# A change to a kernel

A Trainium2 kernel in raw Bass. Each change is traced through the code before it is run; then its result is given, and at the end why.

## The inputs

From the reference program:

~~~python
D_MODEL = 1024
BATCH = 1
SEQ = 512
DEPTH = 2
N_META = 16
BLOCK_Q = 128
MIX_WIDTH = D_MODEL // 2
V_HEAD_DIM = 64
MLA_HEADS = MIX_WIDTH // V_HEAD_DIM
QK_NOPE_DIM = 64
QK_ROPE_DIM = 32
QK_HEAD_DIM = QK_NOPE_DIM + QK_ROPE_DIM
Q_LORA_RANK = 3 * D_MODEL // 8
KV_LORA_RANK = D_MODEL // 4
ROPE_BASE = 10000.0
CONV_WIDTH = MIX_WIDTH
CONV_K = 3
S5_WIDTH = MIX_WIDTH
S5_GROUP = 16
S5_GROUPS = S5_WIDTH // S5_GROUP
S5_STATE = 64
N_BRANCH = 3
D_FF = 128 * ((8 * D_MODEL // 3 + 127) // 128)
ALPHA = (2.0 * DEPTH) ** 0.25
BETA = (8.0 * DEPTH) ** -0.25
LN_EPS = 1e-5
RMS_EPS = 1e-6
IN_SPLITS = (Q_LORA_RANK, KV_LORA_RANK, QK_ROPE_DIM, CONV_WIDTH, CONV_WIDTH, CONV_WIDTH, S5_WIDTH, N_BRANCH * D_MODEL)
D_IN = sum(IN_SPLITS)
kernel_name = "hybrid_mla_shortconv_s5_deepnorm_macaron"
~~~

The reference program's inputs, by name, type and shape:

~~~text
x: float32 [1, 512, 1024]
meta: float32 [16, 1024]
ffn1_w_gate: float32 [2, 1024, 2816]
ffn1_w_up: float32 [2, 1024, 2816]
ffn1_w_down: float32 [2, 2816, 1024]
ln1_g: float32 [2, 1024]
ln1_b: float32 [2, 1024]
w_in: float32 [2, 1024, 5792]
mla_q_norm_g: float32 [2, 384]
mla_w_uq: float32 [2, 384, 768]
mla_kv_norm_g: float32 [2, 256]
mla_w_ukv: float32 [2, 256, 1024]
mla_w_o: float32 [2, 512, 1024]
conv_w: float32 [2, 3, 512]
conv_b: float32 [2, 512]
conv_w_out: float32 [2, 512, 1024]
s5_a_re: float32 [2, 32, 64]
s5_a_im: float32 [2, 32, 64]
s5_log_dt: float32 [2, 32]
s5_b_re: float32 [2, 32, 64, 16]
s5_b_im: float32 [2, 32, 64, 16]
s5_c_re: float32 [2, 32, 16, 64]
s5_c_im: float32 [2, 32, 16, 64]
s5_d: float32 [2, 32, 16]
s5_w_glu: float32 [2, 512, 512]
s5_b_glu: float32 [2, 512]
s5_w_out: float32 [2, 512, 1024]
w_o: float32 [2, 1024, 1024]
ln2_g: float32 [2, 1024]
ln2_b: float32 [2, 1024]
ffn2_w_gate: float32 [2, 1024, 2816]
ffn2_w_up: float32 [2, 1024, 2816]
ffn2_w_down: float32 [2, 2816, 1024]
ln3_g: float32 [2, 1024]
ln3_b: float32 [2, 1024]
~~~

## The kernel

This version passes the check below. Parts that the changes do not touch are left out, as marked.

~~~python
import numpy as np
import concourse.bass as bass
from concourse import mybir
from contextlib import ExitStack
P = 128
D_MODEL, SEQ, DEPTH, N_META = 1024, 512, 2, 16
L = SEQ + N_META
HALF = L // 2
TB = 3
SUM_AT = 272
MIX = D_MODEL // 2
HEADS, NOPE, ROPE, VDIM = 8, 64, 32, 64
QKD = NOPE + ROPE
QR, KVR = 3 * D_MODEL // 8, D_MODEL // 4
CONV_K = 3
GROUP, GROUPS, STATE = 16, 32, 64
# ... lines 17 to 20 left out
TC = 8
NC = L // TC
HC = NC // 2
PAIRS = GROUPS // 2
KT = [(i * P, min(P, L - i * P)) for i in range((L + P - 1) // P)]
NQ = len(KT)
# ... lines 27 to 33 left out
C_XBAR = C_KR + ROPE
C_B = C_XBAR + MIX
C_C = C_B + MIX
C_U = C_C + MIX
C_G = C_U + MIX
KR_AT = 64
SLOTS = 4
# ... lines 41 to 46 stand in the diff
PARTS_OF = [[(0, 8), (8, 8), (16, 6)], [(0, 6), (6, 8), (14, 8)]]
LAST = 2
FIRST_CROSSED = 2
FORMS = 7
WHOLE = KD // 2
FFN_TAKES = LAST * KD + WHOLE
TAKES = 2 * FFN_TAKES + WHOLE
HALF_BANK = [(0, 2, 1, 3), (0, 2, 0, 2)]
V_BANK = [4, 5, 2, 3, 0]
WARM = 30
forms_at = lambda part, q: 1 if (part, q) == (0, 1) else 0
ups_at = lambda part, q: (0 if (part, q) == (0, 1) else FORMS, FORMS + 1)
# ... lines 59 to 65 stand in the diff
    for part, (f0, nf) in enumerate(PARTS_OF[w]):
        for q in range(nf // 2):
            at_, whats = base + len(cols), crossed_in(w, part, q)
            GROUPS_AT[w, part, q] = at_
            for what in whats:
                UNIT_AT[w, part, q, what] = at_ + (FORMS * what if len(whats) == 2 else forms_at(part, q))
                UNITS.append((w, part, q, what))
# ... lines 73 to 76 left out
            elif whats:
# ... lines 78 to 89 left out
B_GLU = B_V + 2
B_HEAD = B_GLU + MT
B_MERGE = B_HEAD + 4 * HEADS
B_WO = B_MERGE + 4 * KD
B_FFN2 = B_WO + KD
F2_COLS = ffn_columns(1, B_FFN2)
N_CROSS = len(UNITS)
# ... lines 97 to 110 stand in the diff
HALF_SLOT = 4 * P
def lay_ring():
    owner = [h // 2 - SLOTS for h in range(2 * SLOTS)]
    at_, free, pos = [], [], 0
    for g in range(DEPTH * CH):
        n = 1 if g % CH in IS_FORM else 2
        pos += (g % CH in SKIP_HALF)
# ... lines 118 to 124 left out
    assert at_[:CH] == at_[CH:]
    return [h * HALF_SLOT for h in at_[:CH]], free
# ... lines 127 to 138 left out
PC_N = 77
# ... lines 140 to 152 left out
EVERY, OWN = Span(0, TB), Span(N_META, 2)
def stream(l):
    return OWN if l == DEPTH - 1 else EVERY
def norm_span(n):
    return OWN if n >= 3 * DEPTH - 2 else EVERY
class Steps:
# ... lines 159 to 172 left out
    def leave(self, times):
        assert self.n - self.start == self.size, (self.n, self.start, self.size)
        self.n = self.start + self.size * times
        self.it = None
    def close(self):
        assert self.n == self.per_layer, (self.n, self.per_layer)
def build(nc, t):
# ... lines 180 to 183 left out
    with ctx:
        UNIT = L * 4
# ... lines 186 to 197 left out
        xh, _ = new("x_hi", [P, KD, L], f32r)
# ... lines 199 to 201 left out
        w_raw, _ = new("w_raw", [P, RAW, 8 * P])
        w_hi, _ = new("w_hi", [P, SLOTS * 8 * P], f32r)
        w_lo, _ = new("w_lo", [P, SLOTS * 8 * P], f32r)
# ... lines 205 to 216 left out
        ident, _ = new("ident", [P, P])
        ones, _ = new("ones", [P, P])
        ones_hi, _ = new("ones_hi", [P, P], f32r)
        mask, _ = new("mask", [P, P])
        rope, _ = new("rope_sine", [P, L])
        rope_sin, _ = new("rope_sine", [P, L])
        par, _ = new("par", [P, PC_N])
        s5lam, _ = new("s5_lambda", [P, 2, PAIRS])
        s5cf, _ = new("s5_coef", [P, 2, PAIRS])
        turn, _ = new("s5_turn", [P, 2, PAIRS])
        decay, _ = new("s5_decay", [P, PAIRS])
        bbar, _ = new("s5_bbar", [P, 2, PAIRS * GROUP])
        same_row, _ = new("s5_same_row", [P, GROUP])
        skip, _ = new("s5_skip", [P, MT, GROUP])
        kr, _ = new("k_rope", [P, L])
        minus_half, _ = new("minus_half", [P, 1])
        tok_mean, _ = new("token_mean", [P, 2, TB])
        tok_root, _ = new("token_root", [P, 2, TB])
        tok_tmp, _ = new("token_tmp", [P, 2, TB])
        small, _ = new("softmax_cols", [P, 4, 2 * NQ])
        assert top[0] <= base + ARENA_WORDS * 4, top[0]
        end = lambda words: U(52) - 4 * words
        cl_at = end(2 * PAIRS * TC * GROUP)
        lfT_at = U(28)
        lfS_at = lfT_at + 4 * 2 * PAIRS * P
        kc_at = lfS_at + 4 * TC * MT * NC
        assert max(lfS_at + 4 * 2 * PAIRS * GROUP * TC, kc_at + 4 * PAIRS * P) <= cl_at
# ... lines 244 to 247 left out
        cl = at("s5_out", [P, 2, PAIRS, TC, GROUP], f32, cl_at)
        lfS = at("s5_in_states", [P, 2, PAIRS, GROUP, TC], f32, lfS_at)
        lfT = at("s5_in", [P, 2, PAIRS, P], f32, lfT_at)
        turns = [at(n, [P, PAIRS, NC], f32, U(k)) for n, k in (("s5_turns_re", 24), ("s5_turns_im", 26))]
        ug = at("s5_u", [P, TC, MT, NC], f32, U(0))
        X = at("s5_state", [P, 2, PAIRS, NC], f32, U(4))
        u8 = at("s5_u_stacked", [P, 8, MT, NC], f32, lfS_at)
        Kc = at("s5_kernels", [P, PAIRS // 2, TC * GROUP], f32, kc_at)
# ... lines 256 to 267 left out
        T = at("s5_toeplitz", [P, 2, PAIRS, TC * GROUP], f32, lfT_at)
# ... lines 269 to 286 left out
        s5p = at("s5_params", [P, 12, PAIRS], f32, stat_off + UNIT)
        tmp = at("s5_tmp", [P, 4, 512], f32, stat_off)
        turned_hi = at("turned_hi", [P, 4, KD // 2, HALF], f32r, U(24))
        turned_lo = at("turned_lo", [P, 4, KD // 2, HALF], f32r, U(32))
        turned_raw = at("turned_raw", [P, 4, KD // 2, HALF], f32, U(32))
        w_pair = at("w_pair", [P, 2, 2, 8 * P], f32, U(40))
        w_sum = at("w_sum", [P, 4, HALF_SLOT], f32, U(48))
        kept = at("crossed_first", [P, HALF], f32, stat_off)
        part_sum = [at(f"crossed_sum{n}", [P, HALF], f32, stat_off + o) for n, o in enumerate((UNIT // 2, 2 * UNIT))]
        beside = [kr[:, 0:HALF_SLOT], *(stat[:, k, 0:HALF_SLOT] for k in (3, 4))]
# ... lines 297 to 303 stand in the diff
            g, k = IS_FORM[c]
            g += l * N_CROSS
            wp, (s1, s2, s3, s4) = w_pair[:, g % 2], sums_of(g)
            return (s1, wp[:, 0, 0:HALF_SLOT], s2, s3, wp[:, 0, HALF_SLOT:8 * P], wp[:, 1, HALF_SLOT:8 * P], s4)[k]
        ghf, yhf, ohf, shf, mhf = (v.bitcast(f32) for v in (gh, yh, oh, sh, mh))
        kvh3, kvl3 = (v[:, 0:2 * L].rearrange("p (k t) -> p k t", k=2) for v in (kvh, kvl))
        ps = ctx.enter_context(nc.psum_tensor("ps", [P, 8, 512], f32))
        apart = lambda k, sp=EVERY: ps[:, 2 * k:2 * k + 2, 0:sp.half]
        def pair(k, sp=EVERY):
# ... lines 313 to 330 left out
        def unit_split(g):
            return g // N_CROSS * CH + UNIT_AT[UNITS[g % N_CROSS]] + (FORMS + RAW)
        def span_of(l, w):
            return stream(l) if w else EVERY
# ... lines 335 to 345 left out
        par_in, s5p_in, b_in, c_in = sem("par_in"), sem("s5p_in"), sem("b_in"), sem("c_in")
        dve_step, passed = sem("dve_step"), sem("passed")
        silu_done, hid_done = sem("silu_done"), sem("hid_done")
        z_taken, ln_sums, ln_stat = sem("z_taken"), sem("ln_sums"), sem("ln_stat")
        ln_square = sem("ln_square")
        ln_mean, ln_var, ln_scaled, ln_hi = sem("ln_mean"), sem("ln_var"), sem("ln_scaled"), sem("ln_hi")
        ln_wide = sem("ln_wide")
        dt_done, trig_in, trig_done, s5_half = sem("dt_done"), sem("trig_in"), sem("trig_done"), sem("s5_half")
# ... lines 354 to 395 left out
        def turn_back(eng, l, steps):
            eng.wait_ge(y_out, (l + 1) * 2 * 16)
            by_step = y_there.rearrange("(s h) q m c -> s q h (m c)", s=TC)
# ... lines 399 to 401 left out
        def _(sp):
# ... lines 403 to 430 left out
            def toeplitz(l, n):
# ... lines 432 to 435 left out
                own = slice(q2 * PAIRS // 2, (q2 + 1) * PAIRS // 2)
                for s in range(TC):
                    sp.dma_start(T[s::TC, x, own, s * GROUP:TC * GROUP],
                                 Kc[32 * n:32 * n + GROUP, :, 0:(TC - s) * GROUP]).then_inc(t_in, 16)
            def load_pair(l, n):
                w, part, q, what = UNITS[n]
                names = ("ffn2_w_gate", "ffn2_w_up") if w else ("ffn1_w_gate", "ffn1_w_up")
                f, g = PARTS_OF[w][part][0] + 2 * q, l * N_CROSS + n
                if n in (FFN2_UNIT, FFN2_UNIT + 1):
                    wait_apart(sp, chunk_done, done_at(l, B_WO + KD - 1))
                elif g >= 2:
                    wait_apart(sp, w_split, unit_split(g - 2))
                for j in range(2):
                    sp.dma_start(w_pair[:, g % 2, j].rearrange("p (k m) -> p k m", k=KD),
                                 rows(t[names[what]], l, 0, KD, (f + j) * P, P)).then_inc(pair_loaded[g % 2], 16)
            def ffn(l, w, wg, wu, wd):
                for part, (f0, nf) in enumerate(PARTS_OF[w]):
                    for q in range(nf // 2):
                        c, whats = GROUPS_AT[w, part, q], crossed_in(w, part, q)
                        if not whats:
# ... lines 456 to 458 left out
                            if part == 0 and crossed_in(w, part, q + 1):
                                load_pair(l, UNITS.index((w, part, q + 1, 0)))
                            continue
                        for what in whats:
                            n = UNITS.index((w, part, q, what))
                            if n + 1 < N_CROSS and UNITS[n + 1][0] == w:
# ... lines 465 to 518 left out
        def _(pool):
# ... lines 520 to 565 left out
        def _(pe):
# ... lines 567 to 578 left out
            def product(out, c, k0, hi, lo, n_tiles, first, last, m=P, at=0, split=None, halves=(0, 1), behind=(),
                        sp=EVERY):
                for n, (w, x) in enumerate(((w_hi, hi), (w_hi, lo), (w_lo, hi))):
                    if 0 < n <= len(behind):
                        behind[n - 1]()
                    if n == 2 and split is not None:
                        split_ready(*split)
                    for k in range(n_tiles):
                        wk = held(w, c, (at + k) * m, (at + k + 1) * m)
                        for dst, tokens in columns(out[0:m], sp, halves):
                            ins = nc.tensor.matmul(dst, wk, x[:, k0 + k, tokens],
# ... lines 590 to 605 stand in the diff
                            if k == 0 and n == 2:
                                split_ready(l, c + j)
                            for dst, tokens in columns(out, sp, halves):
                                ins = nc.tensor.matmul(dst, held(w, c + j, k * P, (k + 1) * P),
                                                       x[:, k, tokens],
                                                       start=k == 0 and n == 0, stop=k == nk - 1 and n == 2)
                        if k == nk - 1 and 1 in halves:
                            ins.then_inc(chunk_done, 1)
                for j, out in enumerate(outs if rests_last else ()):
                    split_ready(l, c + j)
                    for k in range(nk):
                        for dst, tokens in columns(out, sp, halves):
                            nc.tensor.matmul(dst, held(w_lo, c + j, k * P, (k + 1) * P),
                                             hi[:, k, tokens], start=False, stop=k == nk - 1)
            def first_products(l, c, x0, n):
# ... lines 621 to 627 stand in the diff
                rounded(l, c + 3)
                product(pair(3, sp), c + 3, 0, xh, xl, KD, True, True, split=(l, c + 3), halves=(0,), sp=sp)
                by_tiles(l, [pair(0, sp), pair(1, sp)], c, xh, xl, x_ready[1], x0, halves=(1,), sp=sp)
                for j in (2, 3):
                    product(pair(j, sp), c + j, 0, xh, xl, KD, True, True, halves=(1,), sp=sp).then_inc(chunk_done, 1)
            def sum_over_features(src, out, sp=EVERY, by=ones):
                for h in range(2):
# ... lines 635 to 642 left out
            def layer_norm_sums(n, h):
                pe.wait_ge(ln_sums, n * 3 + (h + 3))
                sp = norm_span(n)
                for src, bank in ((stat[:, 1], 4 + h), (stat[:, 2], 6 + h)):
                    for j in range(sp.blocks):
                        t0 = sp.halves[h].start + j * sp.tok
                        ins = nc.tensor.matmul(ps[0:sp.tok, bank, SUM_AT + j:SUM_AT + j + 1], src[:, t0:t0 + sp.tok],
                                               ones[:, 0:1], start=True, stop=True)
                    ins.then_inc(ln_stat, 1)
# ... lines 652 to 664 left out
            def last_tiles(l, which, c, hi, lo, nk):
# ... lines 666 to 668 left out
                for h in range(2):
                    for d in range(WHOLE, KD):
# ... lines 671 to 686 left out
                        if h == 1 and d == WHOLE:
                            layer_norm_sums(n, 0)
                        if h == 1 and d == WHOLE + 1:
                            spread_root(n, 0)
            def crossed(l, unit, banks, free):
                c, g, w = UNIT_AT[unit], l * N_CROSS + UNITS.index(unit), unit[0]
# ... lines 693 to 696 left out
                own = lambda k, cols: [v[:, k, cols] for v in (xh, xl)]
                def form(n, bank, xs, start):
                    rounded(l, c + n)
                    for i, (wx, x) in enumerate(((w_hi, xs[0]), (w_hi, xs[1]), (w_lo, xs[0]))):
                        if i == 2:
                            split_ready(l, c + n)
                        for k in range(KD // 2):
                            ins = nc.tensor.matmul(ps[:, banks + bank, 0:sp.half], held(wx, c + n, k * P, (k + 1) * P), x[:, k],
                                                   start=start and i == 0 and k == 0,
                                                   stop=i == 2 and k == KD // 2 - 1, skip_group_check=True)
# ... lines 707 to 710 left out
                form(1, 0, own(low, first), True)
# ... lines 712 to 719 left out
                form(4, 0, own(high, first), False)
# ... lines 721 to 724 left out
                form(6, 1, own(high, second), False)
            def crossed_group(l, w, part, q, a, t0):
# ... lines 727 to 743 left out
                elif after_regular:
# ... lines 745 to 750 left out
                elif after_regular:
# ... lines 752 to 869 left out
            def conv(l):
                for n in range(3 * MT):
# ... lines 872 to 875 left out
                    elif n == 1:
                        pe.wait_ge(kr_taken, l + 1)
                    elif n < 4:
# ... lines 879 to 886 left out
            def s5_kernels(l):
# ... lines 888 to 891 left out
                for q2, x, g in where:
                    out = ps[at_row(q2, x):at_row(q2, x) + GROUP, g, :].rearrange("p (m k) -> p m k", m=MT)
                    qg = 2 * (2 * q2 + x) + g
                    nc.tensor.matmul(out[:, :, 0:GROUP], ident[:, GROUP * qg:GROUP * (qg + 1)], skip[:], start=True,
                                     stop=False, skip_group_check=True)
                for m in range(MT):
                    for ri in range(2):
                        for q2, x, g in where:
                            p, r = 4 * m + 2 * q2 + x, slice(64 * g, 64 * g + 64)
                            ins = nc.tensor.matmul(ps[at_row(q2, x):at_row(q2, x) + GROUP, g, m * P:(m + 1) * P],
                                                   bbar[r, ri, p * GROUP:(p + 1) * GROUP],
                                                   cl[r, ri, p].rearrange("p s h -> p (s h)"),
                                                   start=False, stop=ri == 1, skip_group_check=True)
                ins.then_inc(k_ready, 1)
            def s5_outputs(l):
                pe.wait_ge(t_in, (l + 1) * 4 * TC * 16)
                for m in range(MT):
# ... lines 909 to 913 left out
                    for g in range(2):
                        for q in range(4):
                            for t in range(2):
                                nc.tensor.matmul(ps[64 * t:64 * t + 64, a + g, q * NC:(q + 1) * NC],
                                                 T[:, q % 2, (q // 2 * 2 + g) * MT + m, 64 * t:64 * t + 64], u8[:, 2 * q + g, m],
                                                 start=q == 0, stop=False, skip_group_check=True)
                    pe.wait_ge(scan_back, l * MT + (m + 1))
                    for q in range(4):
                        p = 4 * m + q
                        for ri in range(2):
                            for t in range(2):
                                for g in range(2):
                                    r = slice(64 * g, 64 * g + 64)
                                    ins = nc.tensor.matmul(
                                        ps[64 * t:64 * t + 64, a + g, q * NC:(q + 1) * NC],
                                        cl[r, ri, p, 4 * t:4 * t + 4].rearrange("p s h -> p (s h)"), X[r, ri, p, :],
                                        start=False, stop=ri == 1, skip_group_check=True)
# ... lines 931 to 956 left out
            def heads(l):
# ... lines 958 to 1008 left out
                def values_ready(h0, b, tiles, last):
# ... lines 1010 to 1013 left out
                    elif last:
# ... lines 1015 to 1019 left out
                def values_sum(i, h0, b, blocks):
                    for k, part in blocks:
# ... lines 1022 to 1025 left out
                        ins = nc.tensor.matmul(
                            ps[64 * part:64 * part + 64, o_bank(i, b, part), q0 - first:end - first],
                            vb[0:nk, b, k, :], PT[0:nk, k, q0:end],
                            start=k == 0, stop=stop, skip_group_check=True)
# ... lines 1030 to 1129 left out
            for n in range(WARM):
                nc.tensor.matmul(ps[:, 7, 0:P], ones[:], ones[:], start=True, stop=True)
# ... lines 1132 to 1141 left out
            layer_norm_sums(3 * DEPTH - 1, 1)
# ... lines 1143 to 1145 left out
        def _(act):
            def ACTV(out, in_, f=ACT.Copy, **kw):
                return nc.scalar.activation(out, in_, f, **kw)
            def round_ahead(l, c, per4=0, i=None, times=1):
# ... lines 1150 to 1157 left out
                assert FREE_AFTER[l * CH + c] == l * CH + c - SLOTS
# ... lines 1159 to 1163 left out
                ACTV(held(w_hi, c, 0, n), w_raw[:, raw_of(c), 0:n]).then_inc(w_rounded, 1)
            def round_at(l, c):
                for n in ROUND_AT.get(l * CH + c, ()):
                    k, wait = n - l * CH, FREE_AFTER[n] + 1 + SLOTS
                    assert k < CH
# ... lines 1169 to 1172 left out
                    else:
                        g, f = IS_FORM[k]
                        g += l * N_CROSS
                        act.wait_ge(pair_loaded[g % 2], (g // 2 + 1) * 32)
                        if f in SUM_FORM:
                            act.wait_ge(sum_made, 4 * g + (SUM_FORM.index(f) + 1))
                        src = form_of(l, k)
                    ACTV(held(w_hi, k), src).then_inc(w_rounded, 1)
            def square(l, which, k, h=None):
# ... lines 1182 to 1189 left out
                if k == 0:
                    ins = ACTV(apart(3, sp), two(z[:, k, cols]), ACT.Square)
                else:
                    ins = ACTV(stat[:, 3 + k % 2, cols], z[:, k, cols], ACT.Square)
                ins.then_inc(ln_square, 1)
            def norm_tile(l, which, k, h):
# ... lines 1196 to 1201 left out
                if h == 0:
                    ACTV(xh[:, k, sp.halves[0]], ps[:, 1 + 2 * (k % 2), 0:sp.half], ACT.Identity,
                         bias=par[:, col:col + 1]).then_inc(ln_hi, 1)
                    return
                ACTV(z[:, k, sp.halves[1]], z[:, k, sp.halves[1]], ACT.Identity, bias=par[:, col:col + 1]).then_inc(ln_out[1], 1)
# ... lines 1207 to 1209 left out
                ACTV(xh[:, k, sp.halves[1]], z[:, k, sp.halves[1]]).then_inc(ln_hi, 1)
            def norm_out(l, which, k):
                col = PC_LN + which * 16 + 8 + k
                sp = norm_span(l * 3 + which)
                if which == 2:
# ... lines 1215 to 1218 left out
                    ACTV(z[:, k, sp.halves[0]], ps[:, 1 + 2 * (k % 2), 0:sp.half], ACT.Identity,
# ... lines 1220 to 1241 left out
            def ffn(l, w):
                sp, turned_0 = span_of(l, w), (2 * l + w) * 4
                tiles_0 = (2 * l + w) * NF
                def silu(f, src, scale):
                    ACTV(two(glf[:, f, sp.all]), src, ACT.Silu, scale=scale).then_inc(silu_done, 1)
                def round_turned(n):
                    act.wait_ge(turned_made, turned_0 + (n + 1))
                    cols = slice(0, sp.half)
                    ACTV(turned_hi[:, n, :, cols], turned_raw[:, n, :, cols],
                         scale=-1.0 if n == 1 else 1.0).then_inc(turned_hi_done, 1)
                def round_hidden(part, f):
                    for j in range(2):
                        act.wait_ge(hid_made, l * len(HID_AT) + (HID_AT[w, part, f + j] + 1))
                        ACTV(two(gh[:, f + j, sp.all]), apart(2 + j, sp)).then_inc(hid_rounded, 1)
                def copy_block(n, k):
                    g = l * N_CROSS + n
                    if n not in BESIDE:
                        return
                    _, part, q, what = UNITS[n]
                    if k == 0:
                        act.wait_ge(pair_loaded[g % 2], (g // 2 + 1) * 32)
                        done = tiles_0 + PARTS_OF[w][part][0] + 2 * q + 2
                        act.wait_ge(*((hid_done, done) if what else (silu_done, done)))
                    j, h = ((1, 0), (0, 0), (0, 1))[k]
                    ACTV(copy_bank(g, k), w_pair[:, g % 2, j, h * HALF_SLOT:(h + 1) * HALF_SLOT]).then_inc(block_copied, 1)
                def unit(part, q, what):
                    at_ = (w, part, q, what)
                    n = UNITS.index(at_)
                    c, g = UNIT_AT[at_], l * N_CROSS + n
                    def keep():
# ... lines 1272 to 1274 left out
                        ACTV(kept[:, 0:sp.half], ps[:, 4 * what, 0:sp.half]).then_inc(first_kept, 1)
# ... lines 1276 to 1283 left out
                    if what == 0:
                        if q and (w, part, q - 1, 1) in UNITS:
# ... lines 1286 to 1291 left out
                    if what:
# ... lines 1293 to 1296 left out
                        round_at(l, c + k)
                    if what == 0:
                        act.wait_ge(crossed_step, 5 * g + 5)
                def first_group():
                    c = GROUPS_AT[w, 0, 0]
                    if w:
                        round_turned(0)
                        round_turned(1)
# ... lines 1305 to 1322 stand in the diff
                    round_turned(3)
                    round_at(l, c + 3)
                def regular_group(part, q):
                    for j in range(2):
                        c = GROUPS_AT[0, part, q] + 2 * j
                        round_at(l, c)
                        act.wait_ge(chunk_done, done_at(l, c))
# ... lines 1330 to 1336 left out
                for part, (f0, nf) in enumerate(PARTS_OF[w]):
# ... lines 1338 to 1349 left out
                            unit(part, q, 1)
                        else:
                            for k in range(forms_at(part, q) + FORMS, FORMS + 2):
                                round_at(l, c + k)
                    if len(crossed_in(w, part, nf // 2 - 1)) == 2:
                        round_hidden(part, nf - 2)
                    bd = DOWN_AT[w][part]
# ... lines 1357 to 1362 stand in the diff
                                for g in range(2):
                                    r = slice(64 * g, 64 * g + 64)
                                    act.dma_start(cl[r, :, :, 0].rearrange("p k q h -> p (k q) h"),
                                                  own_c[ds(l, 1), r, :, :, g].rearrange("a p k q h -> (a p) (k q) h")).then_inc(c_in, 16)
                layer_norm(l, 2 * w, bd)
            def take_turned(l, n):
                act.wait_ge(lf_turned, l * 8 + (n + 1))
                ACTV(lfT[:, n % 2, 4 * (n // 2):4 * (n // 2) + 4],
                     ps[:, TURN_BANK[n], :].rearrange("p (q n) -> p q n", q=4)).then_inc(lf_taken, 1)
            def take_kernels(l):
                act.wait_ge(k_ready, l + 1)
                for n in range(4):
                    r = slice(32 * n, 32 * n + GROUP)
                    ACTV(Kc[r].rearrange("p (g m) k -> p g (m k)", g=2), ps[r, 0:2, :]).then_inc(k_taken, 1)
# ... lines 1377 to 1387 left out
            ACTV(tok_tmp[:, 0, 0:1], ones[:, 0:1], ACT.Silu).then_inc(table_set, 1)
# ... lines 1389 to 1395 left out
            for l in range(DEPTH):
# ... lines 1397 to 1399 left out
                act.dma_start(par[:], t["par"][ds(l, 1)].rearrange("a p c -> (a p) c")).then_inc(par_in, 16)
                act.dma_start(s5p[:, 0:3], t["s5_par"][ds(l, 1)].rearrange("a p k c -> (a p) k c")).then_inc(s5p_in, 16)
                act.dma_start(bbar[:], t["s5_b_own"][ds(l, 1)].rearrange("a p k c -> (a p) k c")).then_inc(b_in, 16)
                ffn(l, 0)
                for n in range(N_M1):
                    c = B_M1 + n
                    if n == MT:
                        wait_apart(act, m1_taken, l * (N_M1 - 1) + (MT + 4))
                        for qg in range(8):
                            act.dma_start(u8[:, qg].rearrange("p m c -> p (m c)"),
                                          ug[GROUP * qg:GROUP * (qg + 1)].rearrange("h s m c -> h s (m c)")
# ... lines 1411 to 1419 left out
                    if n < MT:
                        for h in range(2):
                            out = ug[:, :, n, h * HC:(h + 1) * HC]
                            ins = ACTV(out, src[:, h].rearrange("p (c s) -> p s c", s=TC))
                        ins.then_inc(m1_taken, 1)
                    elif n < MT + 3:
                        ACTV(two(cqf[:, n - MT]), src).then_inc(m1_taken, 1)
                    else:
                        ACTV(two(kvf[:, n - MT - 3]), src).then_inc(m1_taken, 1)
                act.wait_ge(rms_taken, l + 1)
                ACTV(stat[:, 3:5], stat[:, 3:5], ACT.Sqrt).then_inc(rms_sd, 1)
                for n in range(3 * MT):
                    round_ahead(l, B_CONV + n)
                    if n == 9:
                        for m in range(MT):
                            act.wait_ge(y_ready, l * MT + (m + 1))
                            a = 2 + 2 * (m % 2)
                            ACTV(u8[:, :, m].rearrange("p (q g) c -> p g q c", g=2),
# ... lines 1438 to 1445 left out
                for b in range(2):
                    for r0 in (NOPE, NOPE + ROPE):
                        ins = ACTV(kT[r0:r0 + ROPE, b], kr[NOPE:QKD])
# ... lines 1449 to 1451 left out
                for k in range(NQ):
                    act.wait_ge(v_done, l * NQ + (k + 1))
                    ACTV(V[:, k], ps[:, V_BANK[k], :]).then_inc(v_taken, 1)
                for m in range(MT):
# ... lines 1456 to 1461 left out
                    ACTV(two(stat[:, m]), pair(MT - 1 - m), ACT.Sigmoid,
                         bias=par[:, PC_GB + m:PC_GB + m + 1]).then_inc(glu_sig, 1)
                def take_q(i, b):
                    c = B_HEAD + 4 * b
                    act.wait_ge(chunk_done, done_at(l, c) + i * 8)
                    ACTV(two(qT[0:NOPE, b]), pair(q_pair(i, b))[0:NOPE]).then_inc(q_copied, 1)
                def take_k(i):
                    act.wait_ge(chunk_done, done_at(l, B_HEAD + 1) + i * 8)
                    for b in range(2):
                        ACTV(two(kT[0:NOPE, b]), pair(k_pair(i))[NOPE * b:NOPE * (b + 1)]).then_inc(k_copied, 1)
                def take_v(i, b):
                    ACTV(vb[:, b], V[:, :, ds((i * 2 + b) * VDIM, VDIM)]).then_inc(vb_done, 1)
                def take_gate(i, b):
                    act.wait_ge(chunk_done, done_at(l, B_HEAD + 4 * b + 2) + i * 8)
                    act.wait_ge(conv_mul, l * HEADS + i * 2 + b)
                    ACTV(two(stat[:, 0, stream(l).all]), pair(own_pair(i, b), stream(l)), ACT.Tanh,
                         scale=0.5).then_inc(conv_sig, 1)
                def exps(i, b, j):
# ... lines 1480 to 1486 left out
                    ACTV(dst, src, ACT.Exp, scale=QKD ** -0.5, bias=small[0:nq, 1, col:col + 1],
                         accum_out=small[0:nq, 2, col:col + 1]).then_inc(p_exp, 1)
                def copy_t(i, b, j):
# ... lines 1490 to 1492 left out
                    if j:
                        ACTV(PT[:, 0:j, q0:q0 + P], ps[:, bank, 0:j * P].rearrange("p (k q) -> p k q", q=P))
                    w = min(nq, 32)
                    ACTV(PT[0:EDGE, j, j * P:j * P + EDGE], edge(b, j)[:, w - EDGE:w]).then_inc(pt_done, 1)
                def take_o(i, b):
                    wait_apart(act, pv_done, 2 * (l * HEADS) + i * 4 + 2 * (b + 1))
                    for part in range(2):
                        first, end = PV_AT[part:part + 2]
                        ins = ACTV(olf[64 * b:64 * b + 64, ds(i, 1), first:end].rearrange("p a t -> p (a t)"),
# ... lines 1502 to 1548 left out
                with act.Fori(0, KD // 2) as i:
                    for n in range(4):
# ... lines 1551 to 1554 left out
                        ACTV(two(stat[:, n % 2, stream(l).all]), pair(2 * (n % 2), stream(l)), ACT.Tanh, scale=0.5).then_inc(gate_sig, 1)
# ... lines 1556 to 1559 left out
        def _(dve):
# ... lines 1561 to 1568 left out
            def layer_norm(l, which, st, scale, bd):
# ... lines 1570 to 1572 left out
                def take(k):
                    dve.wait_ge(chunk_done, done_at(l, bd + k))
                    ins = stt(two(z[:, k, sp.all]), pair(k % 2, sp), scale, two(z[:, k, sp.all]), MUL, ADD)
# ... lines 1576 to 1581 left out
                def take_half(k, h):
# ... lines 1583 to 1587 left out
                    ins = stt(z[:, k, cols], ps[:, HALF_BANK[h][k - WHOLE], 0:sp.half], scale, z[:, k, cols], MUL, ADD)
# ... lines 1589 to 1622 left out
                def tail(h):
# ... lines 1624 to 1634 left out
                    if h and which == 1:
                        dve.wait_ge(x_ready[0], (n + 2) * KD)
                        own = sp.halves[0]
                        st.done(tt(z[:, :, own], xhf[:, :, own], xlf[:, :, own], ADD))
# ... lines 1639 to 1678 left out
            def ffn(l, w, st):
# ... lines 1680 to 1697 left out
                def add_weights(m, which=range(4)):
                    g = l * N_CROSS + m
                    wp, s = w_pair[:, g % 2], sums_of(g)
                    a11, a12, a21, a22 = (wp[:, j, h * HALF_SLOT:(h + 1) * HALF_SLOT] for j in range(2) for h in range(2))
                    dve.wait_ge(pair_loaded[g % 2], (g // 2 + 1) * 32)
                    for k in which:
                        before = m - 1 if k == 0 else m - 2
                        if before >= (FFN2_UNIT if w else 0):
                            dve.wait_ge(w_split, l * CH + UNIT_AT[UNITS[before]] + (SUM_FORM[k] + 1 + RAW))
# ... lines 1707 to 1715 left out
                def combine(at_, steps=range(5)):
                    c, g, what = UNIT_AT[at_], l * N_CROSS + UNITS.index(at_), at_[3]
                    bank = lambda k: ps[:, 4 * what + k, 0:sp.half]
                    own, u2, u3 = (v[:, 0:sp.half] for v in (kept, *part_sum))
                    dve.wait_ge(first_kept, g + 1)
                    for k in steps:
                        out, a, b, form = ((u2, own, bank(3), 2), (u3, u2, bank(2), 3), (bank(3), u3, bank(1), 3),
# ... lines 1723 to 1735 left out
                def first_groups():
                    c = GROUPS_AT[w, 0, 0]
                    turn_inputs()
                    if w:
                        turned_rest(0)
                        add_weights(FFN2_UNIT, (0, 1))
                        turned_rest(1)
                        hidden(0, 0, c + 1, 1)
                        add_weights(FFN2_UNIT, (2,))
                        turned_rest(2)
# ... lines 1746 to 1760 stand in the diff
                        hidden(part, 2 * q + j, GROUPS_AT[0, part, q] + (2 * j + 1), 2 * j + 1)
                        for k in OUT_STEPS[2 * q + j]:
                            out_step(l, k, st)
                        if 2 * q + j == PARTS_OF[0][part][1] - 2:
                            layer_norm_shift(sp)
                for part, (f0, nf) in enumerate(PARTS_OF[w]):
                    bd = DOWN_AT[w][part]
                    t0 = takes_at(l, 2 * w, part)
                    for q in range(nf // 2):
                        c, f, whats = GROUPS_AT[w, part, q], 2 * q, crossed_in(w, part, q)
                        if part == 0 and not whats:
                            if q == 0:
# ... lines 1773 to 1778 stand in the diff
                        if len(whats) == 1:
                            combine(gate, range(3))
                            if q == 1:
                                hidden(part, 1, GROUPS_AT[w, 0, 0] + 3, 3)
                            combine(gate, (3, 4))
                            add_weights(m + 1)
                            hidden(part, f, c + ups_at(part, q)[0], 2)
                            hidden(part, f + 1, c + ups_at(part, q)[1], 3)
                            continue
                        if q and (w, part, q - 1, 1) in UNITS:
# ... lines 1789 to 1807 left out
                        combine(up_unit)
                        make_hidden(part, f)
                        rest_hidden(part, f)
                        if m + 2 < N_CROSS and UNITS[m + 2][0] == w:
                            add_weights(m + 2)
                    if part == LAST:
                        break
                    for d in range(KD):
# ... lines 1816 to 1825 stand in the diff
                q = s5_q
                dve.wait_ge(dt_done, l + 1)
                tt(q(3), q(2), q(0), MUL)
                st.done(tt(q(4), q(2), q(1), MUL))
                st.done(ts(q(5), q(4), TWO_PI_INV, ROUND, MUL, ADD))
                st.done(ts(q(5), q(5), ROUND, None, SUB))
                for c in (PI_A, PI_B, PI_C):
                    st.done(stt(q(4), q(5), -c, q(4), MUL, ADD))
                ts(q(4), q(4), SIN_MAX, -SIN_MAX, ALU.min, ALU.max).then_inc(trig_in, 1)
            def s5_turn(l, st):
                q = s5_q
                dve.wait_ge(trig_done, l + 1)
                st.done(tt(q(7), q(7), q(7), MUL))
                st.done(ts(q(7), q(7), -2.0, 1.0, MUL, ADD))
                tt(s5lam[:, 0], q(3), q(7), MUL)
                tt(s5lam[:, 1], q(3), q(6), MUL)
                mag, re, im = q(3), q(7), q(6)
                for k in range(3):
                    tt(q(8), re, re, MUL)
                    tt(q(9), im, im, MUL)
                    st.done(tt(q(10), re, im, MUL))
                    re, im, up = turn[:, 0], turn[:, 1], decay[:]
                    tt(up, mag, mag, MUL)
                    tt(re, q(8), q(9), SUB)
                    st.done(ts(im, q(10), 2.0, None, MUL))
                    mag = up
            def s5_coefficients(l, st):
                q, re, im = s5_q, turn[:, 0], turn[:, 1]
                tt(q(8), re, re, MUL)
                st.done(tt(q(9), im, im, MUL))
                dve.wait_ge(par_in, l * 16 + 16)
                tt(skip[:], same_row[:].unsqueeze(1).to_broadcast([P, MT, GROUP]),
                   par[:, PC_D:PC_D + MT].unsqueeze(2).to_broadcast([P, MT, GROUP]), MUL).then_inc(skip_made, 1)
                st.done(tt(q(8), q(8), q(9), ADD))
                st.done(ts(q(8), q(8), -0.5, 1.5, MUL, ADD))
                tt(re, re, q(8), MUL)
                st.done(tt(im, im, q(8), MUL))
                tt(q(5), q(0), q(0), MUL)
                st.done(tt(q(8), q(1), q(1), MUL))
                st.done(tt(q(5), q(5), q(8), ADD))
                nc.vector.reciprocal(q(5), q(5))
                st.done(ts(q(8), s5lam[:, 0], -1.0, None, ADD))
                tt(q(3), q(8), q(0), MUL)
                tt(q(4), s5lam[:, 1], q(1), MUL)
                tt(q(6), s5lam[:, 1], q(0), MUL)
                st.done(tt(q(7), q(8), q(1), MUL))
                tt(q(3), q(3), q(4), ADD)
                st.done(tt(q(6), q(6), q(7), SUB))
                tt(s5cf[:, 0], q(3), q(5), MUL)
                tt(s5cf[:, 1], q(6), q(5), MUL)
                st.done(ts(q(11), q(8), 1.0, None, MUL))
                dve.wait_ge(b_in, l * 16 + 16)
            def cmul(st, out, ar, ai, br, bi, n):
                p4 = [tmp[:, k, 0:PAIRS * n].rearrange("p (q h) -> p q h", q=PAIRS) for k in range(4)]
                tt(p4[0], ar, br, MUL)
                tt(p4[1], ai, bi, MUL)
                tt(p4[2], ar, bi, MUL)
                st.done(tt(p4[3], ai, br, MUL))
                flat = len(out[0].shape) == 2
                f = (lambda ap: ap.rearrange("p q h -> p (q h)")) if flat else (lambda ap: ap)
                tt(out[0], f(p4[0]), f(p4[1]), SUB)
                st.done(tt(out[1], f(p4[2]), f(p4[3]), ADD))
# ... lines 1888 to 1898 stand in the diff
                if j == TC - 1:
                    dve.sem_inc(lf_ready, 1)
            def turn_step(l, d, st):
                wr, wi = turns
                if d == 0:
                    dve.memset(wr[:, :, 0:1], 1.0)
                    dve.memset(wi[:, :, 0:1], 0.0)
# ... lines 1906 to 1912 left out
                cmul(st, [v[:, :, k + 1:k + 1 + w] for v in turns], wk[0], wk[1], wr[:, :, 1:1 + w],
                     wi[:, :, 1:1 + w], w)
            def out_step(l, j, st):
# ... lines 1916 to 1918 left out
                lr, li = (s5lam[:, n].unsqueeze(2).to_broadcast([P, PAIRS, GROUP]) for n in range(2))
                br, bi = (cl[:, n, :, j - 1] for n in range(2))
                p4 = [by_pair(tmp[:, k, 0:PAIRS * GROUP]) for k in range(4)]
# ... lines 1922 to 1926 left out
                if j == TC - 1:
# ... lines 1928 to 2015 left out
            def s5_outputs(l, st):
                dve.wait_ge(y_back, (l + 1) * 16 * 8)
                tok = lambda ap: ap.rearrange("p (c s) -> p c s", s=TC)
# ... lines 2019 to 2022 left out
            def gated(l, m):
                tok = lambda ap: ap.rearrange("p (c s) -> p c s", s=TC)
# ... lines 2025 to 2027 left out
            def heads(l, st):
                scale = QKD ** -0.5
# ... lines 2030 to 2034 left out
                def row_max(i, b, j):
# ... lines 2036 to 2044 left out
                    ts(small[0:nq, 1, col:col + 1], small[0:nq, 0, col:col + 1], -scale, None,
# ... lines 2046 to 2121 left out
            dve.memset(ones[:], 1.0).then_inc(ones_set, 1)
            dve.wait_ge(ones_set, 1)
            ts(ones_hi[:], ones[:], 1.0, None, MUL).then_inc(ones_set, 1)
# ... lines 2125 to 2135 left out
            nc.vector.tensor_reduce(same_row[:], ident[:].rearrange("p (b h) -> p h b", h=GROUP), AX.X,
                                    ALU.add).then_inc(ones_set, 1)
            dve.wait_ge(ones_set, 3)
            for l in range(DEPTH):
                st = Steps(dve, dve_step, l, DVE_STEPS)
# ... lines 2141 to 2161 left out
                latent_tiles(l, 0, st)
                conv_tile(l, 3, st)
                s5_outputs(l, st)
                heads(l, st)
                split_branches(l, st)
                merge(l, st)
                layer_norm_shift(stream(l))
# ... lines 2169 to 2175 stand in the diff
    a = {n: np.ascontiguousarray(inp[n]) for n in _WEIGHTS}
    a["x_T"] = np.ascontiguousarray(np.concatenate([inp["meta"], inp["x"][0]], 0).T)
    tiles = lambda v: v.reshape(DEPTH, -1, P).transpose(0, 2, 1)
    cols = []
    for n in ("ln1", "ln2", "ln3"):
        cols += [tiles(inp[n + "_g"]), tiles(inp[n + "_b"])]
    cols += [tiles(inp["mla_q_norm_g"]), tiles(inp["mla_kv_norm_g"])]
# ... lines 2183 to 2190 left out
    def b_states(v):
        v = v.reshape(DEPTH, PAIRS, 2, STATE, GROUP)
        out = np.zeros((DEPTH, 2, STATE, PAIRS, 2, GROUP), v.dtype)
        for g in range(2):
            out[:, g, :, :, g] = v[:, :, g].transpose(0, 2, 1, 3)
        return out.reshape(DEPTH, P, PAIRS * 2 * GROUP)
    def b_own(v):
        return v.reshape(DEPTH, PAIRS, 2, STATE, GROUP).transpose(0, 2, 3, 1, 4).reshape(DEPTH, P, PAIRS * GROUP)
# ... lines 2199 to 2221 left out
~~~

## The check

Each version is built for the chip and then run in the instruction-level simulator with its race detector on. The run must end, and the outputs must be finite and agree with the reference within bounds. A version can fail by a data race, a semaphore race, a deadlock, NaN or inf, wrong values, a read of memory that it has not written, or a refusal by the build. The simulator fills memory that was never written with NaN and refuses most reads of bytes that still belong to an earlier tile.

## Change 1, to the kernel above

~~~diff
--- before.py
+++ after.py
@@ -41,6 +41,9 @@
 RAW = 2
 STATES_AT = 8
 TURN_BANK = [0, 1, 0, 1, 4, 5, 4, 5]
+FILLER = [(4, 8), (0, 7), (0, 10)]
+PARAMETERS = (1, 3, 4)
+IN_BESIDE = 6
 OUT_STEPS = [(1, 2), (3, 4), (5, 6), (7,), (), ()]
 TAKE_WITH = {(0, 0): (), (0, 1): (), (1, 0): (0, 1), (1, 1): (2, 3, 4, 5), (2, 0): (6, 7), (2, 1): ()}
 AHEAD = SLOTS - 1
@@ -59,7 +62,7 @@
 GROUPS_AT, UNIT_AT, DOWN_AT, UNITS, HID_AT = {}, {}, [[], []], [], {}
 def crossed_in(w, part, q):
     if w:
-        return () if (part, q) == (0, 0) else (0, 1) if part else (0,)
+        return () if (part, q) == (0, 0) else (0,) if (part, q) == (0, 1) else (0, 1)
     return () if part == LAST or (part == 0 and q < FIRST_CROSSED) else (0, 1)
 def ffn_columns(w, base):
     cols = []
@@ -97,14 +100,14 @@
 FFN2_UNIT = next(n for n, unit in enumerate(UNITS) if unit[0] == 1)
 BESIDE = [n for n, (w, part, q, what) in enumerate(UNITS)
           if len(crossed_in(w, part, q)) == 2 and (what or (w, part, q - 1, 1) in UNITS)]
-assert N_CROSS % 2 == 0 and FFN2_UNIT % 2 == 0
 CH = B_FFN2 + len(F2_COLS)
 assert not (B_M1 | B_HEAD | B_MERGE | B_WO | B_FFN2) % SLOTS
 COLS = (F1_COLS + [8 * P] * (N_M1 + 3 * MT) + [HEADS * VDIM] * 2 + [MT * P] * MT
         + [3 * P, 2 * P, 8 * P, MT * P, 3 * P, 4 * P, 4 * P, MT * P] * (HEADS // 2) + [8 * P, MT * P] * (2 * KD) + [8 * P] * KD + F2_COLS)
 assert len(COLS) == CH
 IS_FORM = {UNIT_AT[unit] + k: (n, k) for n, unit in enumerate(UNITS) for k in range(FORMS)}
-SKIP_HALF = [UNIT_AT[0, 1, q, what] + 3 for q in (0, 2) for what in range(2)]
+SKIP_HALF = [UNIT_AT[w, part, q, what] + 3 for w, part, q in ((0, 1, 0), (0, 1, 2), (1, 1, 0), (1, 1, 2), (1, 2, 1))
+             for what in range(2)]
 SUM_FORM = (0, 2, 3, 6)
 REGULAR = [c for c in range(CH) if c not in IS_FORM]
 ORDER = {c: n for n, c in enumerate(REGULAR)}
@@ -297,7 +300,7 @@
         def sums_of(g):
             return [w_sum[:, 0], *(beside if g % 2 else (w_sum[:, k] for k in range(1, 4)))]
         def copy_bank(g, k):
-            return ps[:, 4 * (g % 2) + (1, 3, 2)[k], 0:HALF_SLOT]
+            return ps[:, 4 * UNITS[g % N_CROSS][3] + (1, 3, 2)[k], 0:HALF_SLOT]
         def copied_at(l, n, k):
             return (l * len(BESIDE) + BESIDE.index(n)) * 3 + (k + 1)
         def form_of(l, c):
@@ -590,16 +593,23 @@
                                                    start=first and k == 0 and n == 0,
                                                    stop=last and k == n_tiles - 1 and n == 2)
                 return ins
+            def keep_busy(n):
+                for _ in range(n):
+                    nc.tensor.matmul(ps[:, 0, 384:384 + P], ones[:], ones[:], start=False, stop=True, skip_group_check=True)
             def by_tiles(l, outs, c, hi, lo, ready, n0, nk=KD, halves=(0, 1), free=(), at_tile=None, then=None,
-                         sp=EVERY, rests_last=False):
+                         sp=EVERY, rests_last=False, filler=()):
                 for k in range(nk):
                     if k == at_tile:
                         then()
                     for j, out in enumerate(outs):
                         if k == 0:
                             rounded(l, c + j)
+                            if j and j < len(filler):
+                                keep_busy(filler[j])
                             if j < len(free) and free[j]:
                                 pe.wait_ge(*free[j])
+                            if j == 0 and filler:
+                                keep_busy(filler[j])
                         if j == 0:
                             pe.wait_ge(ready, n0 + (k + 1))
                         for n, (w, x) in enumerate(((w_hi, hi), (w_hi, lo), (w_lo, hi))[:2 if rests_last else 3]):
@@ -621,7 +631,8 @@
                 sp = norm_span(n)
                 by_tiles(l, [pair(0, sp), pair(1, sp)], c, xh, xl, x_ready[0], x0, halves=(0,), sp=sp,
                          free=[(z_half[1], n * 4 + (7 + j)) for j in range(2)], at_tile=KD - 2,
-                         then=lambda: layer_norm_sums(n, 1) if n >= 0 else None, rests_last=n < 0)
+                         then=lambda: layer_norm_sums(n, 1) if n >= 0 else None, rests_last=n < 0,
+                         filler=FILLER[n % 3] if n >= 0 else ())
                 rounded(l, c + 2)
                 spreads = [lambda: spread_mean(n, 1), lambda: spread_root(n, 1)] if n >= 0 else []
                 product(pair(2, sp), c + 2, 0, xh, xl, KD, True, True, split=(l, c + 2), halves=(0,), sp=sp, behind=spreads)
@@ -1305,18 +1316,10 @@
                     act.wait_ge(chunk_done, done_at(l, c))
                     silu(0, pair(0, sp), 1.0)
                     round_at(l, c + 1)
-                    if w == 0:
-                        act.wait_ge(s5p_in, l * 16 + 16)
-                        ACTV(s5p[:, 2], s5p[:, 2], ACT.Exp).then_inc(dt_done, 1)
                     act.wait_ge(chunk_done, done_at(l, c + 2))
                     silu(1, pair(2, sp), 1.0)
                     round_at(l, c + 2)
                     if w == 0:
-                        act.wait_ge(trig_in, l + 1)
-                        ACTV(s5p[:, 3], s5p[:, 3], ACT.Exp)
-                        ACTV(s5p[:, 6], s5p[:, 4], ACT.Sin)
-                        ACTV(s5p[:, 7], s5p[:, 4], ACT.Sin, scale=0.5).then_inc(trig_done, 1)
-                        act.wait_ge(par_in, l * 16 + 16)
                         round_turned(0)
                         round_turned(1)
                     round_turned(2)
@@ -1357,6 +1360,15 @@
                     if part < LAST:
                         for d in range(KD):
                             round_at(l, bd + d)
+                            if w == 0 and part == 0 and d == 0:
+                                act.wait_ge(s5p_in, l * 16 + 16)
+                                ACTV(s5p[:, 2], s5p[:, 2], ACT.Exp).then_inc(dt_done, 1)
+                            if w == 0 and part == 0 and d == 2:
+                                act.wait_ge(trig_in, l + 1)
+                                ACTV(s5p[:, 3], s5p[:, 3], ACT.Exp)
+                                ACTV(s5p[:, 6], s5p[:, 4], ACT.Sin)
+                                ACTV(s5p[:, 7], s5p[:, 4], ACT.Sin, scale=0.5).then_inc(trig_done, 1)
+                                act.wait_ge(par_in, l * 16 + 16)
                             if w == 0 and part == 1 and d == 2:
                                 wait_apart(act, w_split, unit_split(l * N_CROSS + FFN2_UNIT - 1))
                                 own_c = t["s5_c"].rearrange("l p k (q g h) -> l p k q g h", g=2, h=GROUP)
@@ -1746,15 +1758,12 @@
                         add_weights(FFN2_UNIT, (3,))
                         turned_rest(3)
                         return
-                    s5_angles(l, st)
                     hidden(0, 0, c + 1, 1)
                     hidden(0, 1, c + 3, 3)
-                    s5_turn(l, st)
                     for k in range(4):
                         turned_rest(k)
                     add_weights(0)
                     hidden(0, 2, c + 5, 1)
-                    s5_coefficients(l, st)
                     hidden(0, 3, c + 7, 3)
                 def regular_group(part, q):
                     for j in range(2):
@@ -1773,6 +1782,9 @@
                                 first_groups()
                             continue
                         if not whats:
+                            if q == 0:
+                                for j in range(IN_BESIDE, TC):
+                                    in_step(l, j, st)
                             regular_group(part, q)
                             continue
                         gate, m = (w, part, q, 0), UNITS.index((w, part, q, 0))
@@ -1816,10 +1828,14 @@
                         dve.wait_ge(chunk_done, done_at(l, bd + d))
                         ins = stt(two(z[:, d, sp.all]), pair(d % 2, sp), 0.5 / ALPHA, two(z[:, d, sp.all]), MUL, ADD)
                         follow(ins, z_taken, t0 + (d + 3))
+                        if w == 0 and part == 0 and d in PARAMETERS:
+                            (s5_angles, s5_turn, s5_coefficients)[PARAMETERS.index(d)](l, st)
                         if w == 0 and part == 1:
                             if d == 0:
                                 dve.wait_ge(w_split, unit_split(l * N_CROSS + FFN2_UNIT - 1))
-                            in_step(l, d, st)
+                                in_coefficients(l, st)
+                            elif d <= IN_BESIDE:
+                                in_step(l, d - 1, st)
                 layer_norm(l, 2 * w, st, 0.5 / ALPHA, bd)
             s5_q = lambda k: s5p[:, k]
             def s5_angles(l, st):
@@ -1888,11 +1904,12 @@
             def each(ap, n):
                 return ap.unsqueeze(2).to_broadcast([P, PAIRS, n])
             by_pair = lambda ap: ap.rearrange("p (q h) -> p q h", q=PAIRS)
+            def in_coefficients(l, st):
+                own = [by_pair(bbar[:, n]) for n in range(2)]
+                cmul(st, [bbar[:, 0], bbar[:, 1]], each(s5cf[:, 0], GROUP), each(s5cf[:, 1], GROUP), own[0],
+                     own[1], GROUP)
             def in_step(l, j, st):
                 own = [by_pair(bbar[:, n]) for n in range(2)]
-                if j == 0:
-                    cmul(st, [bbar[:, 0], bbar[:, 1]], each(s5cf[:, 0], GROUP), each(s5cf[:, 1], GROUP), own[0],
-                         own[1], GROUP)
                 br, bi = own if j == 0 else [lfS[:, n, :, :, TC - j] for n in range(2)]
                 cmul(st, [lfS[:, n, :, :, TC - 1 - j] for n in range(2)], each(s5lam[:, 0], GROUP),
                      each(s5lam[:, 1], GROUP), br, bi, GROUP)
@@ -2169,7 +2186,7 @@
                 layer_norm(l, 1, st, 0.5 / ALPHA, B_WO)
                 ffn(l, 1, st)
                 st.close()
-DVE_STEPS = 419
+DVE_STEPS = 415
 _WEIGHTS = ("ffn1_w_gate", "ffn1_w_up", "ffn1_w_down", "w_in", "mla_w_uq", "mla_w_ukv", "mla_w_o", "conv_w_out",
             "s5_w_glu", "s5_w_out", "w_o", "ffn2_w_gate", "ffn2_w_up", "ffn2_w_down")
 def _layout(inp):
~~~

### Trace

**1. The hunks, in order.**
- New constants `FILLER`, `PARAMETERS`, `IN_BESIDE`.
- `crossed_in`: FFN 2, part 0, q=2 goes from one crossed unit to two.
- The even-`N_CROSS` assert goes. `SKIP_HALF` gains ten entries, which alters ring places in `w_hi`/`w_lo`.
- `copy_bank`: parity of g becomes `what`. Touches PSUM banks 1-3 and 5-7.
- `keep_busy` and `filler`: PE writes bank 0, columns 384:512, reading `ones`.
- ACT: the `dt_done` and `trig_done` work and the `par_in` wait move to part 0's down loop.
- DVE: `s5_angles`, `s5_turn` and `s5_coefficients` move there too. `in_coefficients` is split out. In-steps 0-5 run at d=1..6 of part 1, and 6-7 at part 2, q=0.
- `DVE_STEPS` goes from 419 to 415.

**2. Unit counts.** FFN 1: part 0 q=2,3 gives 4 and part 1 gives 8, so 12, and `FFN2_UNIT` = 12. FFN 2: q=1 gives 1, q=2 gives 2, parts 1 and 2 give 8 each, so 19. `N_CROSS` = 31, odd. Layer 1 therefore flips the parity of g: n=0 has g=31, n=12 has g=43.

**3. Does odd `N_CROSS` break the load semaphores?** Slot g%2 gets 2 DMAs of 16 per unit, and waits use `(g // 2 + 1) * 32`. For g=31 that is 16*32; slot 1 has served g=1,3,...,31, sixteen loads. For g=32, slot 0 has served 0,...,32, seventeen, and the threshold is 17*32. Overwriting is guarded by `unit_split(g - 2)`: g=31 waits for g=29, layer 0's n=29, the slot's last owner. Units 12 and 13 wait for the end of W_O. The two loads alternate slots in either parity. Exact.

**4. Sum buffers under flipped parity.** `sums_of` picks `kr`, stat 3 and stat 4 for odd g. In layer 1 unit 12 now lands there. Does LN still hold stat 3 and 4, where ACT writes squares into `stat[:, 3 + k % 2]`? `add_weights(FFN2_UNIT, (0, 1))` follows `turn_inputs()` and `turned_rest(0)`. These work on the normalized inputs, which come after the statistics that consume the squares. The bodies of those functions are left out, so the exact wait is not visible. `kr` was last read by the k copies in the attention setup. At m=12 and 13 `before` is 11 at least once and skips a wait; FFN 1's `unit_split(... FFN2_UNIT - 1)` wait on DVE already covers it. For m=14, `before` = 12 for k>0 and 13 for k=0, both waited.

**5. `copy_bank`.** In FFN 2 the units are now 12:(q1,0), 13:(q2,0), 14:(q2,1), 15:(part 1,0). The index parity no longer equals `what`, and `combine` uses banks `4 * what + k`. The old formula would pick the wrong half of PSUM. The new one reads `UNITS[g % N_CROSS][3]`, right for both layers. Unit 14 enters `BESIDE` and `copied_at` uses `len(BESIDE)`, so the counts follow.

**6. Ring periodicity: does `at_[:CH] == at_[CH:]` still hold?** Assume two-half chunks are aligned to even places (lines left out). Old FFN 2: 32 regular chunks = 64 halves, two singles 8+8, doubles 56+56, total 192, divisible by 8. That agrees with the passing code. New: 30 regular chunks = 60, single 8, q=2 double 14, part 1 56+4 skips, part 2 56+2 skips, total 60+8+14+60+58 = 200, divisible by 8. FFN 1: 88+88 = 176. The middle holds a multiple of 4 chunks. The added skips are what make this come out.

**7. Does the group q=2 find its sums?** The single group q=1 ends with `add_weights(m + 1)`, unit 13, and continues. The double group then starts with its gate's sums made, just as FFN 1's q=2 does after `add_weights(0)`. Its close does `add_weights(m + 2)` for unit 15.

**8. `DVE_STEPS`.** Moving the s5 work keeps its number of `st.done` calls; `in_coefficients` holds the same `cmul`. One group loses two `hidden` calls. A drop of 4 fits two steps in each, with `combine` and `make_hidden` counted on their own semaphores. The body of `hidden` is left out, so this is consistent rather than proven.

**9. Do the s5 parameters survive longer in stat 1?** `s5p` is words 528..719 from `stat_off`. `kept` is 0..263, `part_sum` is 264..527 and 1056..1319, and the beside sums start at 1584. None touches 528..719. `tmp` slice 1 (512..767) does, but `cmul` first runs in part 1, d=0, after `s5_coefficients` at part 0, d=4, on the same engine with `st.done` between.

**10. Does `tmp` clobber live sums?** `tmp` slice 3 is 1536..1791 and meets stat 3 from 1584. The wait on the split of unit 11 stands before `in_coefficients`, and unit 10 splits earlier in either parity. Part 2 has no crossed units, and `out_step` already uses `tmp` there.

**11. Can the ACT/DVE exchange deadlock?** ACT: round at d=0, `dt_done`; rounds at d=1 and 2; wait `trig_in`. DVE: take d=1, wait `dt_done`, then `trig_in`; take d=3, wait `trig_done`. Chunk bd+1 was rounded ahead, so DVE can reach `trig_in` without ACT passing d=2. Chunk bd+3 is rounded by then as well. No cycle. ACT's removed `par_in` wait reappears before its layer norm; DVE has its own in `s5_coefficients`, before `layer_norm_shift`.

**12. In-steps.** j=0..5 at d=1..6, and 6,7 at part 2, q=0: eight, in order, with `lf_ready` raised at j=7. `TAKE_WITH` takes the turned tiles from q=1 on, while DVE finishes j=7 before the q=0 hidden tiles, with no new wait. The branch is reached only for part LAST of FFN 1, since the part 0 case continues earlier.

**13. Filler against bank 0's readers.** Only `FILLER[0]` has a nonzero first count. Its four matmuls precede the `x_ready` wait but follow `free[0]`: `z_half[1]` at 4(n+1)+3, the third half-take. `HALF_BANK[1]` = (0,2,0,2) makes that bank 0's last read. LN's ACT reads use banks 1 and 3, and sums use 4-7. The j=1 fillers follow bank 0's own first product. No collision appears.

**14. Filler against accumulation.** The products of the group open at the filler end at column 263 at most, and the filler holds 384..511. The Trainium skill's PSUM page says a matmul without `first_mm` clears no bits, so the open group keeps its sum. The filler overwrites where its bits are clear and adds finite values elsewhere. Nobody reads those columns afterwards without a fresh start, which clears the whole bank in the written quadrants. `s5_kernels` opens with `start=True` in each quadrant. `ones` is set before the warm-up. Group bookkeeping is bypassed by `skip_group_check=True`.

**15. Weighing.** No fault was found. The riskiest access is layer 1's unit 12 sum in `kr` and stat 3/4, placed behind `turn_inputs()`. Next is the filler write to bank 0 ahead of `x_ready`, which `pe.wait_ge(*free[j])` closes. Remaining doubt lies in unseen lines: the ring, the step count, and any other use of parity. The forecast is a pass.

Verdict before the run: it passes the check (chance of passing: 79 in 100).

### Result

The version passed the check. It also gave the right result on a Trainium2 chip.

## Why change 1 passed

A near version failed with a data race:

~~~text
PsumBankConflict: PSUM bank conflict (core 0): DVE READ(ps) and the earlier PE WRITE(ps) both use PSUM bank 7, partitions 0-31, and nothing orders them: the earlier instruction is PE instruction #3176 and engine DVE is only synchronized with PE instructions through #3136.
Prior Instruction I-6502 :  PE Matmult out=[dt.float32@ps_set+3968:[[4096, 128], [1, 128]]] in=[dt.float32@ones_58_set:[[128, 128], [1, 128]], dt.float32@ones_58_set:[[128, 128], [1, 128]]] start_tensor_calc=True stop_tensor_calc=True tile_size=(128, 128) tile_position=(0, 0) 
[cut]
~~~

From that version to this one:

~~~diff
--- before.py
+++ after.py
@@ -43,5 +43,5 @@
 TURN_BANK = [0, 1, 0, 1, 4, 5, 4, 5]
 FILLER = [(4, 8), (0, 7), (0, 10)]
-PARAMETERS = (1, 3, 4, 5)
+PARAMETERS = (1, 3, 4)
 IN_BESIDE = 6
 OUT_STEPS = [(1, 2), (3, 4), (5, 6), (7,), (), ()]
@@ -596,5 +596,5 @@
             def keep_busy(n):
                 for _ in range(n):
-                    nc.tensor.matmul(ps[:, 7, 384:384 + P], ones[:], ones[:], start=True, stop=True, skip_group_check=True)
+                    nc.tensor.matmul(ps[:, 0, 384:384 + P], ones[:], ones[:], start=False, stop=True, skip_group_check=True)
             def by_tiles(l, outs, c, hi, lo, ready, n0, nk=KD, halves=(0, 1), free=(), at_tile=None, then=None,
                          sp=EVERY, rests_last=False, filler=()):
@@ -605,8 +605,10 @@
                         if k == 0:
                             rounded(l, c + j)
-                            if j < len(filler):
+                            if j and j < len(filler):
                                 keep_busy(filler[j])
                             if j < len(free) and free[j]:
                                 pe.wait_ge(*free[j])
+                            if j == 0 and filler:
+                                keep_busy(filler[j])
                         if j == 0:
                             pe.wait_ge(ready, n0 + (k + 1))
@@ -1828,10 +1830,11 @@
                         follow(ins, z_taken, t0 + (d + 3))
                         if w == 0 and part == 0 and d in PARAMETERS:
-                            (s5_angles, s5_turn, s5_coefficients, in_coefficients)[PARAMETERS.index(d)](l, st)
+                            (s5_angles, s5_turn, s5_coefficients)[PARAMETERS.index(d)](l, st)
                         if w == 0 and part == 1:
                             if d == 0:
                                 dve.wait_ge(w_split, unit_split(l * N_CROSS + FFN2_UNIT - 1))
-                            if d < IN_BESIDE:
-                                in_step(l, d, st)
+                                in_coefficients(l, st)
+                            elif d <= IN_BESIDE:
+                                in_step(l, d - 1, st)
                 layer_norm(l, 2 * w, st, 0.5 / ALPHA, bd)
             s5_q = lambda k: s5p[:, k]
~~~

The change could most easily have broken where PE writes filler into a PSUM bank that DVE may still read. In the near version `keep_busy` wrote `ps[:, 7, 384:384 + P]` with `start=True`, and the j=0 filler stood ahead of `pe.wait_ge(*free[j])`. The message names that write: `ps_set+3968` is 7*512 + 384, with `ones` as both operands; the warm-up in bank 7 starts at 3584. It reports that DVE, synchronized with PE only through #3136, reads bank 7 unordered with PE #3176. The DVE read is not named. It is hardly the h=1 norm sum in bank 7: PE writes that sum at tile `KD - 2`, after the filler, so a DVE wait for it would also cover the filler. A likelier read is of the running sum of squares in bank 7, which begins as the k=0 square that ACT writes to `apart(3, sp)`, banks 6 and 7, before those sums; the DVE lines are left out. Disjoint columns do not help: message and PSUM page both judge by bank and quadrant.

Here the filler goes to bank 0, and the j=0 filler follows `free[0]`. That wait is `z_half[1]` at n*4 + 7, which is 4(n+1) + 3, the third half-take. `HALF_BANK[1]` = (0, 2, 0, 2) makes it the last DVE read of bank 0. The j=1 filler comes later in PE order.

That j=1 filler falls inside bank 0's open group. `start=False` keeps the group's written bits, and columns 384 to 511 lie beyond the open group's columns, which end at 263 at most. With `start=True` there the partial sum would be overwritten, by the PSUM page; not run.

The trace in hindsight. The forecast was right. Step 13 decided it, with step 14 for the written bits; together they give the bank, the wait and the open group. A false statement stands in step 1: "gains ten entries". `SKIP_HALF` had 2 groups times 2 = 4 entries and now has 5 times 2 = 10, so it gains six; step 6 rightly counts 4 and 2 added skips, and its totals 192, 200 and 176 recount. Steps 4, 6, 7, 8 and 11 rest partly on left-out lines, and step 8's split of the drop of 4 is a guess. The pass settles the step total 415, since `close` asserts it, and the ring, since `lay_ring` asserts `at_[:CH] == at_[CH:]`. The correct chip run supports layer 1's flipped parity.

To carry over. When idle-time matmuls are added to a PE stream, check by bank and quadrant, not column, that every other engine's last read or write there is waited for before the first of them, and, where an accumulation group is open there, that `start=False` holds and the columns lie beyond the group's.
